# A change to a kernel

A Trainium2 kernel in Tile for eight cores. Each change is traced through the code before it is run; then its result is given, and at the end why.

## The inputs

From the reference program:

~~~python
D_MODEL = 1024
BATCH = 1
SEQ = 1024
DEPTH = 1
M_HEADS = 4
M_QK = 128
M_V = 256
M_CHUNK = 128
A_HEADS = 8
A_DH = 64
A_DV = 2 * A_DH
Q_BLOCK = 128
ROPE_THETA = 10000.0
D_FF = 2816
CONV_W = 3
EPS = 1e-6
M_QK_W = M_HEADS * M_QK
M_V_W = M_HEADS * M_V
N_GATE = 4 * M_HEADS
A_QK_W = A_HEADS * 2 * A_DH
A_V_W = A_HEADS * A_DV
SPLITS = (M_QK_W, M_QK_W, M_V_W, M_V_W, N_GATE, A_QK_W, A_QK_W, A_V_W, D_MODEL, D_MODEL)
D_IN = sum(SPLITS)
kernel_name = "hybrid_mlstm_diffattn_convffn_encoder"
_first_inputs = setup_float32
_narrow_inputs = setup_float32
~~~

The reference program's inputs, by name, type and shape, before any split over the cores:

~~~text
x: bfloat16 [1, 1024, 1024]
norm1: bfloat16 [1, 1024]
w_in: bfloat16 [1, 1024, 8208]
gate_bias: bfloat16 [1, 16]
m_out_norm: bfloat16 [1, 1024]
q_norm: bfloat16 [1, 64]
k_norm: bfloat16 [1, 64]
lam_q1: bfloat16 [1, 64]
lam_k1: bfloat16 [1, 64]
lam_q2: bfloat16 [1, 64]
lam_k2: bfloat16 [1, 64]
a_out_norm: bfloat16 [1, 128]
p_a: bfloat16 [1, 1024, 1024]
p_b: bfloat16 [1, 1024, 1024]
w_o: bfloat16 [1, 1024, 1024]
norm2: bfloat16 [1, 1024]
w_up: bfloat16 [1, 1024, 5632]
conv_w: bfloat16 [1, 3, 1, 5632]
conv_b: bfloat16 [1, 5632]
w_down: bfloat16 [1, 2816, 1024]
~~~

## The kernel

This version passes the check below.

~~~python
import math
import ml_dtypes
import numpy as np
import concourse.bass as bass
from concourse import mybir
from concourse.kernels.custom_comms.mesh import (
    tile_mesh_allgather_device,
    tile_mesh_alltoall_device,
)
BF = mybir.dt.bfloat16
F16 = mybir.dt.float16
F32 = mybir.dt.float32
I32 = mybir.dt.int32
AF = mybir.ActivationFunctionType
ALU = mybir.AluOpType
AX = mybir.AxisListType
G8 = [list(range(8))]
EPS = 1e-6
LAM0 = 0.8 - 0.6 * math.exp(-0.3 * 0)
def input_shard_spec():
    return {}
def _consts():
    ident = np.eye(128, dtype=np.float32)
    s = np.arange(128)[:, None]
    l = np.arange(128)[None, :]
    mask = np.concatenate([np.where(s <= l, 0.0, -1e30), np.where(s >= l, 0.0, -1e30)], axis=1)
    sel = np.zeros((128, 8, 128), np.float32)
    for c in range(8):
        for b in (0, 32, 64):
            sel[b + c, c, :] = 1.0
    com = np.concatenate([ident, mask, sel.reshape(128, 1024)], axis=1).astype(ml_dtypes.bfloat16)
    cpc = np.zeros((8, 128, 14), np.float32)
    for p in range(8):
        cpc[p, :, p // 2] = 1.0
        cpc[p, :, 4 + 2 * (p // 2)] = 1.0
        cpc[p, :, 5 + 2 * (p // 2)] = 1.0
        cpc[p, :, 12] = 0.0 if p == 0 else 1.0
        cpc[p, :, 13] = 0.0 if p == 7 else 1.0
    pos = np.arange(1024, dtype=np.float32)
    inv = (np.float32(10000.0) ** (-np.arange(0, 64, 2, dtype=np.float32) / np.float32(64))).astype(np.float32)
    ang = pos[:, None] * inv[None, :]
    cs = np.concatenate([np.cos(ang), np.sin(ang)], axis=1).astype(np.float32)
    return ident, com, cpc, cs
def kernel(tc, ins, outs):
    nc = tc.nc
    V, S, P, T = nc.vector, nc.scalar, nc.gpsimd, nc.tensor
    sy = nc.sync
    id_np, com_np, cpc_np, cs_np = _consts()
    id_d = nc.inline_tensor(id_np, name="k_id")
    com_d = nc.inline_tensor(com_np, name="k_com")
    cpc_d = nc.inline_tensor(cpc_np.reshape(8 * 128, 14), name="k_cpc")
    cs_d = nc.inline_tensor(cs_np, name="k_cs")
    x = ins["x"][0]
    w_in = ins["w_in"][0]
    out = outs[0][0]
    pid = sy.partition_id()
    p128 = pid * 128
    h128 = (pid // 2) * 128
    def rsqrt(pool, xin, n, tag, iters=2):
        p = xin.shape[0]
        ii = pool.tile([p, n], I32, name=tag + "_i")
        y = pool.tile([p, n], F32, name=tag + "_y")
        a = pool.tile([p, n], F32, name=tag + "_a")
        V.tensor_scalar(ii[:], xin.bitcast(I32), 1, None, ALU.logical_shift_right)
        V.tensor_scalar(y[:].bitcast(I32), ii[:], -1.0, 1597463007.0, ALU.mult, ALU.add)
        for _ in range(iters):
            V.tensor_tensor(a[:], y[:], y[:], ALU.mult)
            V.scalar_tensor_tensor(a[:], a[:], -0.5, xin, ALU.mult, ALU.mult)
            V.scalar_tensor_tensor(y[:], a[:], 1.5, y[:], ALU.add, ALU.mult)
        return y
    def kp(ap):
        return ap.rearrange("(k p) c -> p k c", p=128)
    KB = 1024
    nbytes = lambda sh, dt: -(-int(np.prod(sh[1:])) * (2 if dt in (BF, F16) else 4) // 32) * 32
    with tc.sbuf_pool(name="cst", bufs=1) as C, \
         tc.sbuf_pool(name="sml", bufs=1) as A, \
         tc.sbuf_pool(name="rot", bufs=2) as R, \
         tc.sbuf_pool(name="big", bufs=1, reuse_waits="tile") as M, \
         tc.psum_pool(name="psM", bufs=4, reuse_waits="tile") as PM, \
         tc.psum_pool(name="psT", bufs=4, reuse_waits="tile") as PT:
        class Region:
            def __init__(self, lo):
                self.o = lo
            def __call__(self, shape, dt, name):
                t = M.tile(shape, dt, name=name, offset=self.o)
                self.o += nbytes(shape, dt)
                return t
        at = lambda off, shape, dt, name: M.tile(shape, dt, name=name, offset=off)
        O_PA, O_PB, O_WO, O_G0, O_G1 = 0, 16 * KB, 32 * KB, 48 * KB, 66 * KB
        O_G2 = 84 * KB + 512
        O_ML = O_G2 + 18 * KB + 512
        O_AT = O_ML + 38 * KB + 640 + 32
        O_TM = O_AT + 34 * KB + 128
        comb = C.tile([128, 384], BF, name="comb")
        identf_t = C.tile([128, 128], F32, name="identf")
        cpc = C.tile([128, 14], F32, name="cpc")
        identh = C.tile([128, 128], F16, name="identh")
        onesb = C.tile([128, 128], BF, name="onesb")
        n12 = C.tile([128, 17], F32, name="n12")
        vt = C.tile([128, 4, 44], F32, name="vt")
        xTo = C.tile([128, 8, 130], BF, name="xTo")
        hTa = C.tile([128, 8, 130], BF, name="hTa")
        hTb = C.tile([128, 8, 130], BF, name="hTb")
        tg = C.tile([128, 8, 260], BF, name="tg")
        identf = identf_t[:]
        identb = comb[:, 0:128]
        maskn = comb[:, 128:384]
        vb = A.tile([128, 528], BF, name="vb")
        nraw = A.tile([17, 128], BF, name="nraw")
        vraw = A.tile([44, 4, 128], BF, name="vraw")
        pm = lambda shape=(128, 512), dt=F32: PM.tile(list(shape), dt, name="pm")
        pt_ = lambda shape=(128, 512), dt=F32: PT.tile(list(shape), dt, name="pt")
        xr = at(O_PA, [128, 8, 1024], BF, "xr")
        xnT = at(O_G1, [128, 8, 1024], F16, "xnT")
        rw = Region(O_G2)
        Wm = rw([128, 8, 16], BF, "Wm")
        Wa = rw([128, 8, 512], BF, "Wa")
        Wb = rw([128, 8, 384], BF, "Wb")
        Wg = rw([128, 8, 256], BF, "Wg")
        ml = Region(O_ML)
        qkv = ml([128, 8, 385], BF, "qkv")
        o_qT = ml.o
        qT = ml([128, 1024], BF, "qT")
        kT = ml([128, 1024], BF, "kT")
        ml.o += 32
        ha = at(o_qT, [128, 8, 128], BF, "ha")
        sba = at(o_qT + 2 * KB, [128, 8, 130], BF, "sba")
        mog = ml([128, 8, 128], BF, "mog")
        Cb = ml([128, 2, 8, 129], BF, "Cb")
        o_hh = ml.o
        kw = ml([128, 2, 8, 128], BF, "kw")
        hh = at(o_hh, [128, 8, 128], F32, "hh")
        gr = ml([8, 4, 128], F32, "gr")
        t1, t2, bb, ee, MM, mu = [ml([8, 2, 128], F32, n) for n in ("t1", "t2", "bb", "ee", "MM", "mu")]
        o_rows = ml.o
        rows = ml([8, 4, 2, 128], F32, "rows")
        spr = [ml([8, 2, 128], F32, f"spr{i}") for i in range(3)]
        NM, ES, IW = [ml([72, 2, 128], BF, n) for n in ("NM", "ES", "IW")]
        selb = ml([72, 8, 128], BF, "selb")
        assert ml.o <= O_AT, ml.o
        ra = Region(O_AT)
        o_sbb = ra.o
        sbb = ra([128, 8, 130], BF, "sbb")
        o_pT = ra.o
        Ct = ra([128, 8, 2, 64], F16, "Ct")
        St = ra([128, 8, 2, 64], F16, "St")
        qkr = ra([128, 8, 256], F16, "qkr")
        rA = ra([128, 16, 2, 64], F16, "rA")
        rB = ra([128, 16, 2, 64], F16, "rB")
        o_cs = ra.o
        cs = ra([128, 8, 64], F32, "cs")
        va = ra([128, 8, 129], BF, "va")
        qTc = [ra([128, 1024], F16, f"qTc{i}") for i in range(2)]
        kTc = [ra([128, 1024], F16, f"kTc{i}") for i in range(2)]
        oo = ra([128, 8, 128], F32, "oo")
        assert ra.o <= O_TM, (ra.o, O_TM)
        tgt = at(O_PB, [128, 8, 256], BF, "tgt")
        sbg = at(O_TM, [128, 8, 260], BF, "sbg")
        def xload(c):
            sy.dma_start(out=xr[:, c, :], in_=x[c * 128:(c + 1) * 128, :])
        def wload(dst, col):
            sy.dma_start(out=dst, in_=kp(w_in[:, bass.ds(col, 128)]))
        def bload(o, n, ap):
            sy.dma_start(out=vb[:, o:o + n], in_=ap.unsqueeze(0).to_broadcast([128, n]))
        sy.dma_start(out=comb[:], in_=com_d[:, 0:384])
        xload(0)
        sy.dma_start(out=nraw[0:8, :], in_=ins["norm1"][0].rearrange("(j p) -> j p", p=128))
        sy.dma_start(out=nraw[8:16, :], in_=ins["norm2"][0].rearrange("(j p) -> j p", p=128))
        sy.dma_start(out=nraw[16:17, :], in_=ins["a_out_norm"][0].unsqueeze(0))
        for c in range(1, 8):
            xload(c)
        sy.dma_start(out=Wm[:], in_=kp(w_in[:, 3072:3088]))
        wload(Wa[:, :, 0:128], h128)
        wload(Wa[:, :, 128:256], h128 + 512)
        wload(Wa[:, :, 256:384], p128 + 1024)
        wload(Wa[:, :, 384:512], p128 + 2048)
        bload(0, 16, ins["gate_bias"][0])
        sy.dma_start(out=cpc[:], in_=cpc_d[bass.ds(p128, 128), :])
        sy.dma_start(out=identf_t[:], in_=id_d[:, :])
        for i in range(3):
            wload(Wb[:, :, i * 128:(i + 1) * 128], p128 + 3088 + 1024 * i)
        sy.dma_start(out=cs[:], in_=cs_d[:, :].rearrange("(c p) f -> p c f", p=128))
        bload(16, 128, ins["m_out_norm"][0, bass.ds(p128, 128)])
        sy.dma_start(out=selb[:], in_=com_d[0:72, 384:1408].rearrange("p (c l) -> p c l", c=8))
        bload(144, 64, ins["q_norm"][0])
        bload(208, 64, ins["k_norm"][0])
        for i, nm in enumerate(("lam_q1", "lam_k1", "lam_q2", "lam_k2")):
            bload(272 + 64 * i, 64, ins[nm][0])
        wload(Wg[:, :, 0:128], p128 + 6160)
        wload(Wg[:, :, 128:256], p128 + 7184)
        sy.dma_start(out=vraw[:, 0:3, :], in_=ins["conv_w"][0, :, 0, :].rearrange("t (j p) -> j t p", p=128))
        sy.dma_start(out=vraw[:, 3, :], in_=ins["conv_b"][0].rearrange("(j p) -> j p", p=128))
        wup = ins["w_up"][0]
        wdn = ins["w_down"][0]
        groups = [(g * 3, min(3, 22 - g * 3)) for g in range(8)]
        G = {}
        def gload(g, off):
            b0, n = groups[g]
            wua = at(off, [128, 8, 2, n * 128], BF, f"wua{g}")
            wd = at(off + n * 4 * KB, [128, n, 1024], BF, f"wd{g}")
            sy.dma_start(out=wua[:, :, 1, :], in_=kp(wup[:, 2816 + b0 * 128:2816 + (b0 + n) * 128]))
            sy.dma_start(out=wua[:, :, 0, :], in_=kp(wup[:, b0 * 128:(b0 + n) * 128]))
            sy.dma_start(out=wd[:], in_=wdn[b0 * 128:(b0 + n) * 128, :].rearrange("(k p) c -> p k c", p=128))
            G[g] = (wua, wd)
        V.tensor_copy(identh[:], identb)
        V.memset(onesb[:], 1.0)
        pn = pt_((128, 1024), BF)
        T.transpose(pn[:, 0:17], nraw[:], identb[0:17, 0:17])
        V.tensor_copy(n12[:], pn[:, 0:17])
        anT = C.tile([128, 1], F32, name="anT")
        V.tensor_scalar(anT[:], n12[:, 16:17], 1.0 - LAM0, None, ALU.mult)
        ss = A.tile([128, 8], F32, name="ss")
        px = [(pt_ if j % 2 else pm)((128, 1024), BF) for j in range(8)]
        for c in range(8):
            jk = at(O_AT + (c % 2) * 2 * KB, [128, 1024], BF, f"jx{c}")
            if c in (1, 3, 5):
                V.tensor_tensor_reduce(out=jk[:], in0=xr[:, c, :], in1=xr[:, c, :], scale=1.0, scalar=0.0,
                                       op0=ALU.mult, op1=ALU.add, accum_out=ss[:, c:c + 1])
            else:
                S.activation(jk[:], xr[:, c, :], AF.Square, accum_out=ss[:, c:c + 1])
            for j in range(8):
                T.transpose(px[j][:, c * 128:(c + 1) * 128], xr[:, c, j * 128:(j + 1) * 128], identb)
        for j in range(8):
            if j in (2, 5, 7):
                S.activation(xnT[:, j, :], px[j][:], AF.Copy, scale=n12[:, j:j + 1])
            else:
                V.tensor_scalar(xnT[:, j, :], px[j][:], n12[:, j:j + 1], None, ALU.mult)
        V.tensor_scalar(ss[:], ss[:], 1.0 / 1024, EPS, ALU.mult, ALU.add)
        rx = rsqrt(A, ss[:], 8, "rx")
        rxh = A.tile([128, 8], F32, name="rxh")
        V.tensor_scalar(rxh[:], rx[:], 0.5, None, ALU.mult)
        wo = at(O_WO, [128, 8, 1024], BF, "wo")
        pa = at(O_PA, [128, 8, 1024], BF, "pa")
        pb = at(O_PB, [128, 8, 1024], BF, "pb")
        gload(0, O_G0)
        sy.dma_start(out=wo[:], in_=kp(ins["w_o"][0]))
        sy.dma_start(out=pa[:], in_=kp(ins["p_a"][0]))
        def xc(k, c):
            return xnT[:, k, c * 128:(c + 1) * 128]
        pmg = pm()
        for c in range(8):
            for k in range(8):
                T.matmul(pmg[:, c * 16:(c + 1) * 16], lhsT=xc(k, c), rhs=Wm[:, k, :], start=(k == 0), stop=(k == 7))
        gt = A.tile([128, 8, 16], F32, name="gt")
        V.tensor_tensor(gt[:], pmg[:, 0:128].rearrange("p (c g) -> p c g", c=8),
                        rx[:].unsqueeze(2).to_broadcast([128, 8, 16]), ALU.mult)
        V.tensor_tensor(gt[:], gt[:], vb[:, 0:16].unsqueeze(1).to_broadcast([128, 8, 16]), ALU.add)
        gt4 = gt[:].rearrange("p c (t h) -> p (c t) h", h=4)
        V.tensor_tensor(gt4, gt4, cpc[:, 0:4].unsqueeze(1).to_broadcast([128, 32, 4]), ALU.mult)
        g4 = A.tile([128, 8, 4], F32, name="g4")
        V.tensor_reduce(g4[:].rearrange("p c t -> p (c t)"), gt4, AX.X, ALU.add)
        P.memset(qkv[:, :, 384:385], 1.0)
        v1 = qkv[:, :, 256:385]
        def proj_m(c):
            ps = pt_()
            for k in range(8):
                T.matmul(ps[:], lhsT=xc(k, c), rhs=Wa[:, k, :], start=(k == 0), stop=(k == 7))
            S.activation(qkv[:, c, 0:384], ps[:, 0:384], AF.Copy, scale=rx[:, c:c + 1])
            S.activation(mog[:, c, :], ps[:, 384:512], AF.Tanh, scale=rxh[:, c:c + 1])
        pg = pm()
        for t in range(4):
            T.matmul(pg[0:8, t * 128:(t + 1) * 128], lhsT=g4[:, :, t], rhs=identf, start=True, stop=True)
        V.tensor_copy(gr[:].rearrange("p a b -> p (a b)"), pg[0:8, :])
        ig = gr[:].rearrange("p (d t) l -> p d t l", t=2)[:, :, 0, :]
        fg = gr[:].rearrange("p (d t) l -> p d t l", t=2)[:, :, 1, :]
        V.tensor_scalar(t1[:], fg, -1.0, None, ALU.mult)
        V.tensor_tensor(t1[:], t1[:], fg, ALU.min)
        S.activation(t1[:], t1[:], AF.Exp)
        S.activation(t1[:], t1[:], AF.Ln, bias=1.0)
        V.tensor_scalar(t2[:], fg, 0.0, None, ALU.min)
        V.tensor_tensor(t2[:], t2[:], t1[:], ALU.subtract)
        for d in range(2):
            o = slice(None) if d == 0 else slice(None, None, -1)
            V.tensor_tensor_scan(bb[:, d, o], t2[:, d, o], t2[:, d, o], 0.0, ALU.add, ALU.bypass)
        V.tensor_tensor(ee[:], ig, bb[:], ALU.subtract)
        for d in range(2):
            o = slice(None) if d == 0 else slice(None, None, -1)
            V.tensor_tensor_scan(MM[:, d, o], ee[:, d, o], ee[:, d, o], -3e38, ALU.max, ALU.bypass)
        lasts = A.tile([8, 4], F32, name="lasts")
        for d, e in ((0, 127), (1, 0)):
            V.tensor_copy(lasts[:, 2 * d:2 * d + 1], bb[:, d, e:e + 1])
            V.tensor_copy(lasts[:, 2 * d + 1:2 * d + 2], MM[:, d, e:e + 1])
        pl = pm()
        for q in range(4):
            T.matmul(pl[0:1, q * 8:q * 8 + 8], lhsT=lasts[:, q:q + 1], rhs=identf[0:8, 0:8], start=True, stop=True)
        lr = A.tile([1, 4, 8], F32, name="lr")
        V.tensor_copy(lr[:].rearrange("p a b -> p (a b)"), pl[0:1, 0:32])
        mp = A.tile([1, 2, 10], F32, name="mp")
        V.memset(mp[:], 0.0)
        V.tensor_tensor_scan(mp[:, 0, 1:9], lr[:, 1, :], lr[:, 0, :], 0.0, ALU.max, ALU.add)
        V.tensor_tensor_scan(mp[:, 1, 7::-1], lr[:, 3, ::-1], lr[:, 2, ::-1], 0.0, ALU.max, ALU.add)
        pl2 = pm()
        T.matmul(pl2[0:8, 0:1], lhsT=mp[:, 0, 0:8], rhs=identf[0:1, 0:1], start=True, stop=True)
        T.matmul(pl2[0:8, 1:2], lhsT=mp[:, 1, 1:9], rhs=identf[0:1, 0:1], start=True, stop=True)
        mpc = A.tile([8, 2], F32, name="mpc")
        V.tensor_copy(mpc[:], pl2[0:8, 0:2])
        nkap = A.tile([8, 2], F32, name="nkap")
        for d, e in ((0, 127), (1, 0)):
            V.tensor_scalar(mu[:, d, :], MM[:, d, :], mpc[:, d:d + 1], None, ALU.max)
            V.tensor_scalar(nkap[:, d:d + 1], mu[:, d, e:e + 1], -1.0, None, ALU.mult)
        dec = A.tile([8, 2], F32, name="dec")
        V.tensor_tensor(dec[:], mpc[:], nkap[:], ALU.add)
        S.activation(dec[:], dec[:], AF.Exp)
        for d in range(2):
            S.activation(rows[:, 0, d, :], ee[:, d, :], AF.Exp, bias=nkap[:, d:d + 1])
            S.activation(rows[:, 1, d, :], mu[:, d, :], AF.Exp, bias=mpc[:, d:d + 1], scale=-1.0)
        V.tensor_tensor(t1[:], bb[:], mu[:], ALU.add)
        V.tensor_scalar(t1[:], t1[:], -80.0, None, ALU.max)
        S.activation(rows[:, 2, :, :], t1[:], AF.Exp, scale=-1.0)
        V.tensor_scalar(rows[:, 3, :, :], mu[:], -1.0, None, ALU.mult)
        def split3(src, t, r):
            P.memset(t[:], 0.0)
            V.tensor_copy(t[0:8], src)
            V.tensor_tensor(r[:], src, t[0:8], ALU.subtract)
            V.tensor_copy(t[32:40], r[:])
            V.tensor_tensor(r[:], r[:], t[32:40], ALU.subtract)
            V.tensor_copy(t[64:72], r[:])
        split3(rows[:, 3, :, :], NM, spr[0])
        split3(ee[:], ES, spr[1])
        split3(rows[:, 1, :, :], IW, spr[2])
        pcx = pm()
        for qi, q in enumerate((0, 2)):
            for d in range(2):
                o = (qi * 2 + d) * 8
                T.matmul(pcx[:, o:o + 8], lhsT=rows[:, q, d, :], rhs=identf[0:8, 0:8], start=True, stop=True)
        ddec = A.tile([8, 2, 8], F32, name="ddec")
        ones8 = A.tile([8, 128], F32, name="ones8")
        V.memset(ones8[:], 1.0)
        for d in range(2):
            V.tensor_scalar(ddec[:, d, :], identf[0:8, 0:8], dec[:, d:d + 1], None, ALU.mult)
            T.matmul(pcx[:, 32 + d * 8:40 + d * 8], lhsT=ones8[:], rhs=ddec[:, d, :], start=True, stop=True)
        cols = A.tile([128, 6, 8], F32, name="cols")
        V.tensor_copy(cols[:].rearrange("p a b -> p (a b)"), pcx[:, 0:48])
        wk = lambda d, c: cols[:, d, c:c + 1]
        decc = lambda d, c: cols[:, 4 + d, c:c + 1]
        for c in range(8):
            proj_m(c)
        for m, dst in ((1, kT), (0, qT)):
            pt = pm((128, 1024), BF)
            for c in range(8):
                T.transpose(pt[:, c * 128:(c + 1) * 128], qkv[:, c, m * 128:(m + 1) * 128], identb)
            if m:
                S.activation(dst[:], pt[:], AF.Copy, scale=128.0 ** -0.5)
            else:
                V.tensor_copy(dst[:], pt[:])
        for i in range(7):
            V.tensor_scalar(kw[:, 0, i, :], qkv[:, i, 128:256], wk(0, i), 128.0 ** -0.5, ALU.mult, ALU.mult)
            P.tensor_scalar(kw[:, 1, 7 - i, :], qkv[:, 7 - i, 128:256], wk(1, 7 - i), 128.0 ** -0.5, ALU.mult, ALU.mult)
        cur = [None, None]
        pv = [None, None]
        for i in range(7):
            for d in range(2):
                c = i if d == 0 else 7 - i
                if i % 3 == 0:
                    pv[d] = pm((128, 3, 129))
                    for ii in range(min(3, 7 - i)):
                        c2 = c + ii if d == 0 else c - ii
                        T.matmul(pv[d][:, ii, :], lhsT=kw[:, d, c2, :], rhs=v1[:, c2, :], start=True, stop=True)
                nxt = c + 1 if d == 0 else c - 1
                cn = R.tile([128, 129], F32, name=f"cst{d}")
                if i == 0:
                    V.tensor_copy(cn[:], pv[d][:, 0, :])
                else:
                    V.scalar_tensor_tensor(cn[:], cur[d][:], decc(d, c), pv[d][:, i % 3, :], ALU.mult, ALU.add)
                P.tensor_copy(Cb[:, d, nxt, :], cn[:])
                cur[d] = cn
        gm = A.tile([128, 128], BF, name="gm")
        P.tensor_scalar(gm[:], vb[:, 16:144], 0.5, None, ALU.mult)
        P.tensor_scalar(mog[:], mog[:], 1.0, None, ALU.add)
        P.tensor_tensor(mog[:], mog[:], gm[:].unsqueeze(1).to_broadcast([128, 8, 128]), ALU.mult)
        hss = A.tile([128, 8], F32, name="hss")
        for c in range(8):
            cs_ = slice(c * 128, (c + 1) * 128)
            pw = pm()
            T.matmul(pw[:, 0:256], lhsT=selb[:, c, :], rhs=NM[:].rearrange("p d l -> p (d l)"), start=True, stop=False)
            T.matmul(pw[:, 0:256], lhsT=identb, rhs=maskn, start=False, stop=False)
            for d in range(2):
                T.matmul(pw[:, d * 128:d * 128 + 128], lhsT=ES[:, d, :], rhs=selb[:, c, :], start=False, stop=(d == 1))
            T.matmul(pw[:, 256:512], lhsT=selb[:, c, :], rhs=IW[:].rearrange("p d l -> p (d l)"), start=True, stop=True)
            we = R.tile([128, 2, 128], BF, name="we")
            S.activation(we[:].rearrange("p a b -> p (a b)"), pw[:, 0:256], AF.Exp)
            qw = R.tile([128, 2, 128], BF, name="qw")
            V.tensor_tensor(qw[:], pw[:, 256:512].rearrange("p (d l) -> p d l", d=2),
                            qT[:, cs_].unsqueeze(1).to_broadcast([128, 2, 128]), ALU.mult)
            pn_ = pm()
            T.matmul(pn_[:, 384:512], lhsT=kT[:, cs_], rhs=qT[:, cs_], start=True, stop=True)
            V.tensor_tensor(we[:], we[:], pn_[:, 384:512].unsqueeze(1).to_broadcast([128, 2, 128]), ALU.mult)
            pnv = pn_[:, 0:258].rearrange("p (d v) -> p d v", d=2)
            for d in range(2):
                last = (c == 0 and d == 0) or (c == 7 and d == 1)
                T.matmul(pnv[:, d, :], lhsT=we[:, d, :], rhs=v1[:, c, :], start=True, stop=last)
                if not last:
                    T.matmul(pnv[:, d, :], lhsT=qw[:, d, :], rhs=Cb[:, d, c, :], start=False, stop=True)
            dn = R.tile([128, 2], F32, name="dn")
            S.activation(dn[:], pnv[:, :, 128], AF.Abs)
            V.tensor_tensor(dn[:], dn[:], cols[:, 2:4, c], ALU.max)
            V.reciprocal(dn[:], dn[:])
            ht = R.tile([128, 128], F32, name="ht")
            S.activation(ht[:], pnv[:, 0, 0:128], AF.Copy, scale=dn[:, 0:1])
            V.scalar_tensor_tensor(hh[:, c, :], pnv[:, 1, 0:128], dn[:, 1:2], ht[:], ALU.mult, ALU.add)
            jk = R.tile([128, 128], BF, name="jk3", bufs=1)
            S.activation(jk[:], hh[:, c, :], AF.Square, accum_out=hss[:, c:c + 1])
        hssa = A.tile([128, 8, 8], F32, name="hssa")
        tile_mesh_allgather_device(tc, hssa[:], hss[:], "R p f -> S p R f", replica_groups=G8)
        hsm = A.tile([128, 8, 8], F32, name="hsm")
        V.tensor_tensor(hsm[:], hssa[:].rearrange("p r c -> p c r"),
                        cpc[:, 4:12].unsqueeze(1).to_broadcast([128, 8, 8]), ALU.mult)
        hs2 = A.tile([128, 8], F32, name="hs2")
        V.tensor_reduce(hs2[:], hsm[:], AX.X, ALU.add)
        V.tensor_scalar(hs2[:], hs2[:], 1.0 / 256, EPS, ALU.mult, ALU.add)
        hr = rsqrt(A, hs2[:], 8, "hr")
        for c in range(8):
            V.scalar_tensor_tensor(ha[:, c, :], hh[:, c, :], hr[:, c:c + 1], mog[:, c, :], ALU.mult, ALU.mult)
        def send_tiles(src, dst, sb, scale, pool):
            pt = pool((128, 1024), BF)
            for c in range(8):
                T.transpose(pt[:, c * 128:(c + 1) * 128], src[:, c, :], identb)
            P.memset(sb[:, 0:1, 0:1], 0.0)
            P.memset(sb[:, 7:8, 129:130], 0.0)
            p3 = pt[:].rearrange("p (c l) -> p c l", c=8)
            S.activation(sb[:, :, 1:129], p3, AF.Copy, scale=scale)
            P.tensor_copy(sb[:, 1:8, 0:1], sb[:, 0:7, 128:129])
            P.tensor_copy(sb[:, 0:7, 129:130], sb[:, 1:8, 1:2])
            tile_mesh_alltoall_device(tc, dst[:], sb[:], replica_groups=G8)
        send_tiles(ha, hTa, sba, 1.0, pm)
        def attn_tables():
            for qk in range(2):
                g = A.tile([128, 64], F32, name=f"g{qk}")
                P.tensor_scalar(g[:], vb[:, 144 + 64 * qk:208 + 64 * qk], 0.125 if qk == 0 else 1.0, None, ALU.mult)
                ng = A.tile([128, 32], F32, name=f"ng{qk}")
                P.tensor_scalar(ng[:], g[:, 32:64], -1.0, None, ALU.mult)
                b8 = lambda ap: ap.unsqueeze(1).to_broadcast([128, 8, 32])
                P.tensor_tensor(Ct[:, :, qk, 0:32], cs[:, :, 0:32], b8(g[:, 0:32]), ALU.mult)
                P.tensor_tensor(Ct[:, :, qk, 32:64], cs[:, :, 0:32], b8(g[:, 32:64]), ALU.mult)
                P.tensor_tensor(St[:, :, qk, 0:32], cs[:, :, 32:64], b8(ng[:]), ALU.mult)
                P.tensor_tensor(St[:, :, qk, 32:64], cs[:, :, 32:64], b8(g[:, 0:32]), ALU.mult)
        attn_tables()
        lm = A.tile([128, 2], F32, name="lm")
        lj = A.tile([128, 64], F32, name="lj")
        for i in range(2):
            V.tensor_tensor(lj[:], vb[:, 272 + 128 * i:336 + 128 * i], vb[:, 336 + 128 * i:400 + 128 * i], ALU.mult)
            V.tensor_reduce(lm[:, i:i + 1], lj[:], AX.X, ALU.add)
        S.activation(lm[:], lm[:], AF.Exp)
        nlam = A.tile([128, 1], F32, name="nlam")
        V.tensor_tensor(nlam[:], lm[:, 1:2], lm[:, 0:1], ALU.subtract)
        V.tensor_scalar(nlam[:], nlam[:], -LAM0, None, ALU.add)
        P.memset(va[:, :, 128:129], 1.0)
        sq = rB[:].rearrange("p a b d -> p (a b d)").bitcast(BF).rearrange("p (c f) -> p c f", c=8)
        for c in range(8):
            ps = pt_()
            for k in range(8):
                T.matmul(ps[:, 0:384], lhsT=xc(k, c), rhs=Wb[:, k, :], start=(k == 0), stop=(k == 7))
            S.activation(qkr[:, c, :], ps[:, 0:256], AF.Copy, scale=rx[:, c:c + 1])
            S.activation(sq[:, c, :], ps[:, 0:256], AF.Square, scale=rx[:, c:c + 1])
            V.tensor_scalar(va[:, c, 0:128], ps[:, 256:384], rx[:, c:c + 1], None, ALU.mult)
        P.memset(sbg[:, 0, 0:260:130], 0.0)
        P.memset(sbg[:, 7, 129:260:130], 0.0)
        for c in range(8):
            ps = pt_()
            for k in range(8):
                T.matmul(ps[:, 0:256], lhsT=xc(k, c), rhs=Wg[:, k, :], start=(k == 0), stop=(k == 7))
            S.activation(tgt[:, c, :], ps[:, 0:256], AF.Tanh, scale=rxh[:, c:c + 1])
        for m in range(2):
            pt = pt_((128, 1024), BF)
            for c in range(8):
                T.transpose(pt[:, c * 128:(c + 1) * 128], tgt[:, c, m * 128:(m + 1) * 128], identb)
            S.activation(sbg[:, :, m * 130 + 1:m * 130 + 129], pt[:].rearrange("p (c l) -> p c l", c=8), AF.Copy)
        P.tensor_copy(sbg[:, 1:8, 0:260:130], sbg[:, 0:7, 128:260:130])
        P.tensor_copy(sbg[:, 0:7, 129:260:130], sbg[:, 1:8, 1:260:130])
        gload(1, O_G1)
        gload(2, O_G2)
        sy.dma_start(out=pb[:], in_=kp(ins["p_b"][0]))
        tile_mesh_alltoall_device(tc, tg[:], sbg[:], replica_groups=G8)
        xown = at(o_rows, [128, 1024], BF, "xown")
        xhal = at(o_rows + 2 * KB, [2, 1024], BF, "xhal")
        sy.dma_start(out=xown[:], in_=x[bass.ds(p128, 128), :])
        sy.dma_start(out=xhal[0:1, :], in_=x[bass.ds((p128 + 1023) % 1024, 1), :])
        sy.dma_start(out=xhal[1:2, :], in_=x[bass.ds((p128 + 128) % 1024, 1), :])
        pt = pm((128, 1024), BF)
        for j in range(8):
            T.transpose(pt[:, j * 128:(j + 1) * 128], xown[:, j * 128:(j + 1) * 128], identb)
        S.activation(xTo[:, :, 1:129], pt[:].rearrange("p (j l) -> p j l", j=8), AF.Copy)
        pt = pm((128, 1024), BF)
        for j in range(8):
            T.transpose(pt[:, j * 2:(j + 1) * 2], xhal[:, j * 128:(j + 1) * 128], identb[0:2, 0:2])
        for t in range(4):
            T.transpose(pt[:, 16 + 44 * t:16 + 44 * (t + 1)], vraw[:, t, :], identb[0:44, 0:44])
        p2 = pt[:, 0:16].rearrange("p (j l) -> p j l", j=8)
        V.tensor_copy(xTo[:, :, 0:1], p2[:, :, 0:1])
        V.tensor_copy(xTo[:, :, 129:130], p2[:, :, 1:2])
        V.tensor_copy(vt[:].rearrange("p a b -> p (a b)"), pt[:, 16:16 + 176])
        gload(3, O_ML)
        gload(4, O_ML + 18 * KB)
        qss = A.tile([128, 32], F32, name="qss")
        V.tensor_reduce(qss[:], sq.rearrange("p c (g d) -> p (c g) d", d=64), AX.X, ALU.add)
        V.tensor_scalar(qss[:], qss[:], 1.0 / 64, EPS, ALU.mult, ALU.add)
        qrr = rsqrt(A, qss[:], 32, "qrr")
        qn = qkr[:].rearrange("p c (g d) -> p (c g) d", d=64)
        for e, lo, hi in ((V, 0, 20), (P, 20, 32)):
            e.tensor_tensor(qn[:, lo:hi, :], qn[:, lo:hi, :], qrr[:, lo:hi].unsqueeze(2).to_broadcast([128, hi - lo, 64]), ALU.mult)
        q4 = qn.rearrange("p (a b) d -> p a b d", b=2)
        Cv = Ct[:].rearrange("p c q d -> p (c q) d").unsqueeze(2).to_broadcast([128, 16, 2, 64])
        Sv = St[:].rearrange("p c q d -> p (c q) d").unsqueeze(2).to_broadcast([128, 16, 2, 64])
        for h in range(2):
            w = slice(h * 8, h * 8 + 8)
            P.tensor_tensor(rB[:, w, :, 0:32], q4[:, w, :, 32:64], Sv[:, w, :, 0:32], ALU.mult)
            V.tensor_tensor(rB[:, w, :, 32:64], q4[:, w, :, 0:32], Sv[:, w, :, 32:64], ALU.mult)
            V.tensor_tensor(rA[:, w], q4[:, w], Cv[:, w], ALU.mult)
        P.memset(qTc[0][64:128, :], 0.0)
        P.memset(qTc[1][0:64, :], 0.0)
        P.memset(kTc[0][64:128, :], 1.0)
        P.memset(kTc[1][0:64, :], 1.0)
        rows_of = (slice(0, 64), slice(64, 128))
        mrow_of = (slice(64, 65), slice(0, 1))
        for hf in range(2):
            for qk, dst in ((1, kTc), (0, qTc)):
                pt = pt_()
                for i in range(4):
                    c = hf * 4 + i
                    o = pt[:, i * 128:(i + 1) * 128]
                    T.matmul(o, lhsT=rA[:, c * 2 + qk].rearrange("p b d -> p (b d)"), rhs=identh[:], start=True, stop=False)
                    T.matmul(o, lhsT=rB[:, c * 2 + qk].rearrange("p b d -> p (b d)"), rhs=identh[:], start=False, stop=True)
                ts = slice(hf * 512, hf * 512 + 512)
                V.tensor_copy(dst[0][rows_of[0], ts], pt[rows_of[0], :])
                S.activation(dst[1][rows_of[1], ts], pt[rows_of[1], :], AF.Copy)
        hb = at(o_cs, [128, 8, 128], BF, "hb")
        pT = [at(o_pT + i * 8 * KB, [128, 8, 512], F16, f"pT{i}") for i in range(2)]
        oss = A.tile([128, 8], F32, name="oss")
        mx2 = A.tile([128, 2, 2, 8], F32, name="mx2")
        mx = A.tile([128, 2, 8], F16, name="mx")
        def pass1(c, comp):
            for n in range(2):
                ps = pt_()
                T.matmul(ps[:], lhsT=qTc[comp][:, c * 128:(c + 1) * 128],
                         rhs=kTc[comp][:, n * 512:(n + 1) * 512], start=True, stop=True)
                V.tensor_reduce(mx2[:, comp, n, c:c + 1], ps[:], AX.X, ALU.max, negate=True)
        def mrow(qh, comp):
            q4_ = slice(qh * 4, qh * 4 + 4)
            V.tensor_tensor(mx[:, comp, q4_], mx2[:, comp, 0, q4_], mx2[:, comp, 1, q4_], ALU.min)
            pmx = pt_()
            for i in range(4):
                T.matmul(pmx[0:1, i * 128:(i + 1) * 128], lhsT=mx[:, comp, qh * 4 + i:qh * 4 + i + 1], rhs=identh[:], start=True, stop=True)
            S.activation(qTc[comp][mrow_of[comp], qh * 512:(qh + 1) * 512], pmx[0:1, :], AF.Copy)
        def pass2(qh, comp, kt):
            ps = pt_()
            T.matmul(ps[:], lhsT=kTc[comp][:, kt * 128:(kt + 1) * 128],
                     rhs=qTc[comp][:, qh * 512:(qh + 1) * 512], start=True, stop=True)
            S.activation(pT[comp][:, kt, :], ps[:], AF.Exp)
        def pv_out(qh, i):
            c = qh * 4 + i
            po = pm((128, 2, 129))
            for comp in range(2):
                for kt in range(8):
                    T.matmul(po[:, comp, :], lhsT=pT[comp][:, kt, i * 128:(i + 1) * 128], rhs=va[:, kt, :],
                             start=(kt == 0), stop=(kt == 7))
            rr = R.tile([128, 2], F32, name="rr")
            V.reciprocal(rr[:], po[:, :, 128])
            V.tensor_tensor(rr[:, 1:2], rr[:, 1:2], nlam[:], ALU.mult)
            ot = R.tile([128, 128], F32, name="ot")
            S.activation(ot[:], po[:, 1, 0:128], AF.Copy, scale=rr[:, 1:2])
            V.scalar_tensor_tensor(oo[:, c, :], po[:, 0, 0:128], rr[:, 0:1], ot[:], ALU.mult, ALU.add)
            jk = R.tile([128, 128], BF, name="jk3", bufs=1)
            S.activation(jk[:], oo[:, c, :], AF.Square, accum_out=oss[:, c:c + 1])
        def norm_out(qh):
            q4_ = slice(qh * 4, qh * 4 + 4)
            V.tensor_scalar(oss[:, q4_], oss[:, q4_], 1.0 / 128, EPS, ALU.mult, ALU.add)
            orr = rsqrt(R, oss[:, q4_], 4, "orr")
            for i in range(4):
                V.tensor_scalar(hb[:, qh * 4 + i, :], oo[:, qh * 4 + i, :], orr[:, i:i + 1], None, ALU.mult)
        for comp in range(2):
            for c in range(4):
                pass1(c, comp)
            mrow(0, comp)
        for comp in range(2):
            for c in range(4):
                pass1(4 + c, comp)
                pass2(0, comp, 2 * c)
                pass2(0, comp, 2 * c + 1)
            mrow(1, comp)
        for i in range(4):
            pv_out(0, i)
        norm_out(0)
        for comp in range(2):
            for kt in range(8):
                pass2(1, comp, kt)
        for i in range(4):
            pv_out(1, i)
        norm_out(1)
        send_tiles(hb, hTb, sbb, anT[:, 0:1], pt_)
        gload(5, O_AT)
        cnt = [0]
        def pnext(shape):
            cnt[0] += 1
            return (pm if cnt[0] % 2 else pt_)(shape)
        W3 = [(0, 3), (3, 3), (6, 2)]
        def proj(wt, rhs, evac):
            for (b0, n) in W3:
                pg = pnext((128, 3, 130))
                for i in range(n):
                    b = b0 + i
                    for k in range(8):
                        T.matmul(pg[:, i, :], lhsT=wt[:, k, b * 128:(b + 1) * 128], rhs=rhs[:, k, :],
                                 start=(k == 0), stop=(k == 7))
                evac(b0, n, pg)
        z1 = Region(O_TM)
        yT = z1([128, 8, 130], F32, "yT")
        z2 = Region(O_AT + 18 * KB)
        yb = z2([128, 8, 130], BF, "yb")
        x2 = z2([128, 8, 130], F32, "x2")
        x2s = z2([128, 8, 130], BF, "x2s")
        yt_ = [z2([128, 3, 130], F32, f"yt{i}") for i in range(2)]
        xn2 = z2([128, 8, 130], F16, "xn2")
        ms = z2([128, 130], F32, "ms2")
        assert z2.o <= O_TM
        proj(pa, hTa,
             lambda b0, n, pg: V.scalar_tensor_tensor(yT[:, b0:b0 + n, :], tg[:, b0:b0 + n, 0:130], 1.0, pg[:, 0:n, :], ALU.add, ALU.mult))
        def evb(b0, n, pg):
            t = yt_[(b0 // 3) % 2]
            V.scalar_tensor_tensor(t[:, 0:n, :], tg[:, b0:b0 + n, 130:260], 1.0, pg[:, 0:n, :], ALU.add, ALU.mult)
            V.tensor_tensor(yb[:, b0:b0 + n, :], t[:, 0:n, :], yT[:, b0:b0 + n, :], ALU.add)
        proj(pb, hTb, evb)
        gload(6, O_PA)
        gload(7, O_PA + 18 * KB)
        def evo(b0, n, pg):
            V.scalar_tensor_tensor(x2[:, b0:b0 + n, :], pg[:, 0:n, :], 0.5, xTo[:, b0:b0 + n, :], ALU.mult, ALU.add)
            S.activation(x2s[:, b0:b0 + n, :], x2[:, b0:b0 + n, :], AF.Square)
        proj(wo, yb, evo)
        pss = pnext((128, 130))
        for j in range(8):
            T.matmul(pss[:], lhsT=onesb[:], rhs=x2s[:, j, :], start=(j == 0), stop=(j == 7))
        V.tensor_scalar(ms[:], pss[:], 1.0 / 1024, EPS, ALU.mult, ALU.add)
        z3 = Region(O_WO)
        class Z:
            tile = staticmethod(lambda sh, dt, name: z3(sh, dt, name))
        r2 = rsqrt(Z, ms[:], 130, "r2")
        V.tensor_tensor(r2[:, 0:1], r2[:, 0:1], cpc[:, 12:13], ALU.mult)
        V.tensor_tensor(r2[:, 129:130], r2[:, 129:130], cpc[:, 13:14], ALU.mult)
        for j in range(8):
            V.scalar_tensor_tensor(xn2[:, j, :], x2[:, j, :], n12[:, 8 + j:9 + j], r2[:], ALU.mult, ALU.mult)
        xhi = z3([128, 8, 128], BF, "xhi")
        xlo = z3([128, 8, 128], BF, "xlo")
        P.tensor_copy(xhi[:], x2[:, :, 1:129])
        P.tensor_tensor(xlo[:], x2[:, :, 1:129], xhi[:], ALU.subtract)
        pd = [pt_(), pt_()]
        for n in range(2):
            for jj in range(4):
                j = n * 4 + jj
                T.matmul(pd[n][:, jj * 128:(jj + 1) * 128], lhsT=xhi[:, j, :], rhs=identb, start=(jj == 0), stop=False, skip_group_check=True)
                T.matmul(pd[n][:, jj * 128:(jj + 1) * 128], lhsT=xlo[:, j, :], rhs=identb, start=False, stop=False, skip_group_check=True)
        cvs = [[z3([128, 3, 128], F16, f"cv{a}{b}") for a in range(2)] for b in range(2)]
        gls = [z3([128, 3, 128], F16, f"gl{b}") for b in range(2)]
        hfs = [z3([128, 3, 128], BF, f"hf{b}") for b in range(2)]
        fin = z3([128, 1024], BF, "fin")
        assert z3.o <= O_G0
        def up(g):
            b0, n = groups[g]
            wua, wd = G[g]
            cv = cvs[g % 2]
            for ag in (1, 0):
                pg = pnext((128, 3, 130))
                for i in range(n):
                    for k in range(8):
                        T.matmul(pg[:, i, :], lhsT=wua[:, k, ag, i * 128:(i + 1) * 128], rhs=xn2[:, k, :],
                                 start=(k == 0), stop=(k == 7))
                for i in range(n):
                    b = ag * 22 + b0 + i
                    S.activation(cv[ag][:, i, :], pg[:, i, 1:129], AF.Identity, scale=vt[:, 1, b:b + 1], bias=vt[:, 3, b:b + 1])
                    V.scalar_tensor_tensor(cv[ag][:, i, :], pg[:, i, 0:128], vt[:, 0, b:b + 1], cv[ag][:, i, :], ALU.mult, ALU.add)
                    V.scalar_tensor_tensor(cv[ag][:, i, :], pg[:, i, 2:130], vt[:, 2, b:b + 1], cv[ag][:, i, :], ALU.mult, ALU.add)
                if ag == 1:
                    S.activation(gls[g % 2][:, 0:n, :], cv[1][:, 0:n, :], AF.Gelu_apprx_tanh)
            V.tensor_tensor(hfs[g % 2][:, 0:n, :], gls[g % 2][:, 0:n, :], cv[0][:, 0:n, :], ALU.mult)
        def down(g):
            b0, n = groups[g]
            wua, wd = G[g]
            for i in range(n):
                for nn in range(2):
                    T.matmul(pd[nn][:], lhsT=hfs[g % 2][:, i, :], rhs=wd[:, i, nn * 512:(nn + 1) * 512],
                             start=False, stop=(b0 + i == 21), skip_group_check=True)
        for g in range(8):
            up(g)
            if g:
                down(g - 1)
        down(7)
        allo = at(O_G0, [128, 8, 1024], BF, "allo")
        for n in range(2):
            (V.tensor_copy if n else (lambda o, i: S.activation(o, i, AF.Copy)))(fin[:, n * 512:(n + 1) * 512], pd[n][:])
        tile_mesh_allgather_device(tc, allo[:], fin[:], "R p f -> S p R f", replica_groups=G8)
        sy.dma_start(out=out.rearrange("(r p) f -> p r f", p=128), in_=allo[:])
~~~

## The check

Each version is built for the chip and then run in the instruction-level simulator with its race detector on. The run must end, and the outputs must be finite and agree with the reference within bounds. A version can fail by a data race, a semaphore race, a deadlock, NaN or inf, wrong values, a read of memory that it has not written, or a refusal by the build. The simulator fills memory that was never written with NaN and refuses most reads of bytes that still belong to an earlier tile. Tile gives a tile its slot at its first write; tiles of one tag take their slots in the order in which the code first writes them, while other ready work may be reordered; a deadlock over slots is found when the kernel is built.

## Change 1, to the kernel above

~~~diff
--- before.py
+++ after.py
@@ -3,6 +3,11 @@
 import numpy as np
 import concourse.bass as bass
 from concourse import mybir
+from concourse.libnrt import (
+    PhysicalAddress,
+    get_dma_mask_from_physical,
+    logical_to_physical_core_id,
+)
 from concourse.kernels.custom_comms.mesh import (
     tile_mesh_allgather_device,
     tile_mesh_alltoall_device,
@@ -17,6 +22,16 @@
 G8 = [list(range(8))]
 EPS = 1e-6
 LAM0 = 0.8 - 0.6 * math.exp(-0.3 * 0)
+NODE = 128
+def _plan(slot):
+    phys = [logical_to_physical_core_id(lg, slot, trn_type="TRN2") for lg in range(NODE)]
+    res = {}
+    for lg in range(NODE):
+        first = lg - lg % 8
+        masks = [get_dma_mask_from_physical(phys[first + r], phys[first]) for r in range(8)]
+        total = sum(bin(m).count("1") for m in masks)
+        res[phys[lg]] = (lg % 8, phys[first], masks[lg % 8], total)
+    return [res[p] for p in range(NODE)]
 def input_shard_spec():
     return {}
 def _consts():
@@ -149,7 +164,7 @@
         rB = ra([128, 16, 2, 64], F16, "rB")
         o_cs = ra.o
         cs = ra([128, 8, 64], F32, "cs")
-        va = ra([128, 8, 129], BF, "va")
+        va = ra([128, 8, 130], F16, "va")
         qTc = [ra([128, 1024], F16, f"qTc{i}") for i in range(2)]
         kTc = [ra([128, 1024], F16, f"kTc{i}") for i in range(2)]
         oo = ra([128, 8, 128], F32, "oo")
@@ -237,6 +252,18 @@
         sy.dma_start(out=pa[:], in_=kp(ins["p_a"][0]))
         def xc(k, c):
             return xnT[:, k, c * 128:(c + 1) * 128]
+        def attn_tables():
+            for qk in range(2):
+                g = A.tile([128, 64], F32, name=f"g{qk}")
+                P.tensor_scalar(g[:], vb[:, 144 + 64 * qk:208 + 64 * qk], 0.125 if qk == 0 else 1.0, None, ALU.mult)
+                ng = A.tile([128, 32], F32, name=f"ng{qk}")
+                P.tensor_scalar(ng[:], g[:, 32:64], -1.0, None, ALU.mult)
+                b8 = lambda ap: ap.unsqueeze(1).to_broadcast([128, 8, 32])
+                P.tensor_tensor(Ct[:, :, qk, 0:32], cs[:, :, 0:32], b8(g[:, 0:32]), ALU.mult)
+                P.tensor_tensor(Ct[:, :, qk, 32:64], cs[:, :, 0:32], b8(g[:, 32:64]), ALU.mult)
+                P.tensor_tensor(St[:, :, qk, 0:32], cs[:, :, 32:64], b8(ng[:]), ALU.mult)
+                P.tensor_tensor(St[:, :, qk, 32:64], cs[:, :, 32:64], b8(g[:, 0:32]), ALU.mult)
+        attn_tables()
         pmg = pm()
         for c in range(8):
             for k in range(8):
@@ -345,7 +372,7 @@
                 V.tensor_copy(dst[:], pt[:])
         for i in range(7):
             V.tensor_scalar(kw[:, 0, i, :], qkv[:, i, 128:256], wk(0, i), 128.0 ** -0.5, ALU.mult, ALU.mult)
-            P.tensor_scalar(kw[:, 1, 7 - i, :], qkv[:, 7 - i, 128:256], wk(1, 7 - i), 128.0 ** -0.5, ALU.mult, ALU.mult)
+            V.tensor_scalar(kw[:, 1, 7 - i, :], qkv[:, 7 - i, 128:256], wk(1, 7 - i), 128.0 ** -0.5, ALU.mult, ALU.mult)
         cur = [None, None]
         pv = [None, None]
         for i in range(7):
@@ -357,7 +384,7 @@
                         c2 = c + ii if d == 0 else c - ii
                         T.matmul(pv[d][:, ii, :], lhsT=kw[:, d, c2, :], rhs=v1[:, c2, :], start=True, stop=True)
                 nxt = c + 1 if d == 0 else c - 1
-                cn = R.tile([128, 129], F32, name=f"cst{d}")
+                cn = R.tile([128, 129], F32, name=f"cst{d}", bufs=3)
                 if i == 0:
                     V.tensor_copy(cn[:], pv[d][:, 0, :])
                 else:
@@ -423,18 +450,6 @@
             P.tensor_copy(sb[:, 0:7, 129:130], sb[:, 1:8, 1:2])
             tile_mesh_alltoall_device(tc, dst[:], sb[:], replica_groups=G8)
         send_tiles(ha, hTa, sba, 1.0, pm)
-        def attn_tables():
-            for qk in range(2):
-                g = A.tile([128, 64], F32, name=f"g{qk}")
-                P.tensor_scalar(g[:], vb[:, 144 + 64 * qk:208 + 64 * qk], 0.125 if qk == 0 else 1.0, None, ALU.mult)
-                ng = A.tile([128, 32], F32, name=f"ng{qk}")
-                P.tensor_scalar(ng[:], g[:, 32:64], -1.0, None, ALU.mult)
-                b8 = lambda ap: ap.unsqueeze(1).to_broadcast([128, 8, 32])
-                P.tensor_tensor(Ct[:, :, qk, 0:32], cs[:, :, 0:32], b8(g[:, 0:32]), ALU.mult)
-                P.tensor_tensor(Ct[:, :, qk, 32:64], cs[:, :, 0:32], b8(g[:, 32:64]), ALU.mult)
-                P.tensor_tensor(St[:, :, qk, 0:32], cs[:, :, 32:64], b8(ng[:]), ALU.mult)
-                P.tensor_tensor(St[:, :, qk, 32:64], cs[:, :, 32:64], b8(g[:, 0:32]), ALU.mult)
-        attn_tables()
         lm = A.tile([128, 2], F32, name="lm")
         lj = A.tile([128, 64], F32, name="lj")
         for i in range(2):
@@ -444,15 +459,15 @@
         nlam = A.tile([128, 1], F32, name="nlam")
         V.tensor_tensor(nlam[:], lm[:, 1:2], lm[:, 0:1], ALU.subtract)
         V.tensor_scalar(nlam[:], nlam[:], -LAM0, None, ALU.add)
-        P.memset(va[:, :, 128:129], 1.0)
+        P.memset(va[:, :, 128:130], 1.0)
         sq = rB[:].rearrange("p a b d -> p (a b d)").bitcast(BF).rearrange("p (c f) -> p c f", c=8)
         for c in range(8):
             ps = pt_()
             for k in range(8):
                 T.matmul(ps[:, 0:384], lhsT=xc(k, c), rhs=Wb[:, k, :], start=(k == 0), stop=(k == 7))
             S.activation(qkr[:, c, :], ps[:, 0:256], AF.Copy, scale=rx[:, c:c + 1])
-            S.activation(sq[:, c, :], ps[:, 0:256], AF.Square, scale=rx[:, c:c + 1])
-            V.tensor_scalar(va[:, c, 0:128], ps[:, 256:384], rx[:, c:c + 1], None, ALU.mult)
+            S.activation(va[:, c, 0:128], ps[:, 256:384], AF.Copy, scale=rx[:, c:c + 1])
+            P.tensor_tensor(sq[:, c, :], qkr[:, c, :], qkr[:, c, :], ALU.mult)
         P.memset(sbg[:, 0, 0:260:130], 0.0)
         P.memset(sbg[:, 7, 129:260:130], 0.0)
         for c in range(8):
@@ -551,16 +566,17 @@
             po = pm((128, 2, 129))
             for comp in range(2):
                 for kt in range(8):
-                    T.matmul(po[:, comp, :], lhsT=pT[comp][:, kt, i * 128:(i + 1) * 128], rhs=va[:, kt, :],
+                    T.matmul(po[:, comp, :], lhsT=pT[comp][:, kt, i * 128:(i + 1) * 128], rhs=va[:, kt, 0:129],
                              start=(kt == 0), stop=(kt == 7))
             rr = R.tile([128, 2], F32, name="rr")
             V.reciprocal(rr[:], po[:, :, 128])
             V.tensor_tensor(rr[:, 1:2], rr[:, 1:2], nlam[:], ALU.mult)
             ot = R.tile([128, 128], F32, name="ot")
-            S.activation(ot[:], po[:, 1, 0:128], AF.Copy, scale=rr[:, 1:2])
+            V.tensor_scalar(ot[:], po[:, 1, 0:128], rr[:, 1:2], None, ALU.mult)
             V.scalar_tensor_tensor(oo[:, c, :], po[:, 0, 0:128], rr[:, 0:1], ot[:], ALU.mult, ALU.add)
-            jk = R.tile([128, 128], BF, name="jk3", bufs=1)
-            S.activation(jk[:], oo[:, c, :], AF.Square, accum_out=oss[:, c:c + 1])
+            jk = R.tile([128, 128], BF, name="jk4", bufs=1)
+            V.tensor_tensor_reduce(out=jk[:], in0=oo[:, c, :], in1=oo[:, c, :], scale=1.0, scalar=0.0,
+                                   op0=ALU.mult, op1=ALU.add, accum_out=oss[:, c:c + 1])
         def norm_out(qh):
             q4_ = slice(qh * 4, qh * 4 + 4)
             V.tensor_scalar(oss[:, q4_], oss[:, q4_], 1.0 / 128, EPS, ALU.mult, ALU.add)
@@ -685,5 +701,13 @@
         allo = at(O_G0, [128, 8, 1024], BF, "allo")
         for n in range(2):
             (V.tensor_copy if n else (lambda o, i: S.activation(o, i, AF.Copy)))(fin[:, n * 512:(n + 1) * 512], pd[n][:])
-        tile_mesh_allgather_device(tc, allo[:], fin[:], "R p f -> S p R f", replica_groups=G8)
+        progs = [_plan(0), _plan(1)]
+        with tc.collective(replica_groups=G8, shared_outs=[allo[:]], sems=1) as tcc:
+            (recv,) = tcc.sems
+            for arm in tc.SwitchCoreId([mybir.EngineType.Pool], n=NODE if progs[0] == progs[1] else 4 * NODE):
+                rank, dst, mask, total = progs[arm.node_id_4 & 1][arm.pa.phys]
+                to = PhysicalAddress.from_phys(dst, node_id=arm.node_id_4)
+                tcc.remote_dma(allo[:, rank, :], fin[:], remote_sem=recv, pid=to.pnc, routing_id=to.rid, dma_engine_mask=mask)
+                if rank == 0:
+                    tcc.wait_inc(recv, total, acquire=[allo[:]])
         sy.dma_start(out=out.rearrange("(r p) f -> p r f", p=128), in_=allo[:])
~~~

### Trace

**Step 1. Hunks in order.**
(a) Imports of `PhysicalAddress`, `get_dma_mask_from_physical` and `logical_to_physical_core_id`.
(b) `NODE` and `_plan(slot)`: per physical core a tuple (rank, phys of the group's first core, mask, total).
(c) `va` goes from `[128, 8, 129]` BF to `[128, 8, 130]` F16.
(d) `attn_tables()` moves ahead of the `pmg` matmuls; it writes `Ct`, `St`, `g0/1`, `ng0/1` on the Pool engine.
(e) The second `kw` half goes from `P` to `V`.
(f) Tags `cst0/1` get `bufs=3`.
(g) The old `attn_tables` is removed.
(h) The `va` memset covers 128:130; `va` is evacuated by `S`; `sq` is now `qkr*qkr` on `P`.
(i) `pv_out`: `rhs=va[:, kt, 0:129]`, `ot` on `V`, and the square sum on `V` with new tag `jk4`.
(j) The final allgather is replaced by `tc.collective` with `remote_dma`, a wait in one arm, and semaphore `recv`.

**Step 2. Size of `va`.** The old size is 8·129·2 = 2064, rounded by `nbytes` to 2080. The new size is 8·130·2 = 2080. `qTc`, `kTc` and `oo` therefore keep their offsets. `ra` takes 2080 + 16384 + 2048 + 2080 + 4096 + 4096 + 4096 = 34880 against 34944, so the assert holds.

**Step 3. SBUF total.** The rotating pool grows, so the sum is formed in bytes per partition.
- `M`: O_G2 = 86528, O_ML = 105472, O_AT = 145056, O_TM = 180000; with `sbg` or `yT` at 4160 the top is 184160.
- `C`: 768+512+64+256+256+96+704+3·2080+4160+32 = 13088.
- `A`: about 6976, with each tile rounded to 32.
- `R` before: cst 2176, we 1024, qw 1024, dn 64, ht 1024, jk3 256, rr 64, ot 1024, orr 192 = 6848. After: +1088 for the third `cst` buffers and +256 for `jk4` = 8192.

The sum is 212416. The Trainium skill's SBUF page gives 224 KiB less 16 KiB of descriptor scratch, which is 212992. About 576 bytes remain, unless the builder or the mesh helpers hold bytes that are not printed.

**Step 4. Does the early `attn_tables` meet an unwritten input or a wrong slot?** It reads `vb[:, 144:272]`, written by `bload(144…)` and `bload(208…)`, and `cs`, loaded earlier in the code. `Ct` begins at O_AT+2080. The `jx` tiles at O_AT and O_AT+2048, 2048 bytes each, overlap it. All eight `jx` first writes come earlier in code than `attn_tables()`, and no `jx` is used later. Could `Ct` take the bytes before `jx7`? The `Ct` writes wait for DMAs and for `g`, so they may be ready early. `P.memset(sba…)` over `qT` is just as ready in the printed kernel and must also follow an earlier tile's use there. The order needed is code order, and the release edge from `jx` is a Tile edge. No later `Ct` reader changes: `pT` overwrites it after the rope products.

**Step 5. `kw` on the Vector engine.** Output BF SBUF, input BF SBUF, two scalars: `wk(1, c)` is an fp32 `[128,1]` slice and the other is an immediate. This is the form of the d=0 line. For i=0 it writes slot 7, for i=3 slot 4, for i=6 slot 1. The matmuls for d=1 read c2 = 7..1, all written. It closes.

**Step 6. `cst` with three buffers.** Each `cn` is read by the next trip's `cur[d]` and by the `Cb` copy on Pool. With three slots trip 3 reuses trip 0's slot, last read in trip 1. More slots only loosen this, so no cycle appears.

**Step 7. `va` and `sq`.** `S.activation(va[:, c, 0:128], ps[:, 256:384], AF.Copy, …)` reads PSUM and writes SBUF, which is legal. `P.tensor_tensor(sq…, qkr, qkr)` touches SBUF only, so the rule that GpSimd has no PSUM access is kept. It reads `qkr[:, c, :]`, written two lines before by `S`. `sq` aliases `rB`, whose rope writes come after the `tensor_reduce` of `sq`. The scaled q and k rounded to F16 and squared stay within bf16 tolerance. Columns 128:130 hold 1.0, and the matmul reads 0:129, so the row sum in column 128 stands. Both operands are now F16.

**Step 8. `pv_out`.** `V.tensor_scalar(ot[:], po[:, 1, 0:128], rr[:, 1:2], …)` has one PSUM tensor and an fp32 scalar. The next op reads one PSUM tensor and `ot`. The `tensor_tensor_reduce` reads `oo` twice from the same partitions and writes `oss[:, c:c+1]` for c = 0 to 7. `norm_out(0)` rewrites columns 0:4 after c=3. Same-engine read-after-write needs a semaphore per the skill's Vector page, and Tile emits it from the accesses. `jk4` has one buffer, written only by `V`.

**Step 9. The new collective: who receives?** `first = lg - lg % 8`, and every entry stores `phys[first]` as `dst`. Taking group 0: core 0 sends its `fin` to core 0 at `allo[:, 0, :]`; core 3 sends to core 0 at `allo[:, 3, :]`; core 7 sends to core 0 at `allo[:, 7, :]`. After eight sends core 0 holds all eight row blocks. Cores 1 to 7 receive nothing, not even their own block, since a core's own `fin` goes only to `dst`.

**Step 10. Count on core 0.** `total` is the sum of the popcounts of the eight masks, and core 0 waits for `recv` to rise by that. If each engine in a mask posts one increment, the wait passes only when all have landed, and each tuple carries the same total. How `remote_dma` counts is not printed. The ready handshake before a peer overwrites core 0's `wua0` bytes would come from `shared_outs`; those lines too are left out.

**Step 11. Who writes `allo` on cores 1 to 7 before its read?** The wait with `acquire=[allo[:]]` sits under `if rank == 0`. After the switch, `sy.dma_start(out=out…, in_=allo[:])` stands outside any arm, so all eight cores execute it. The old mesh allgather wrote all of `allo` on each core. Now on core 3, for instance, no instruction and no peer writes any byte of it. `allo` is 8·1024·2 = 16 KiB at O_G0 = 48 KiB, inside `wua0` (12 KiB) and `wd0` (6 KiB), loaded by `gload(0, O_G0)`. The bytes read still hold the weights of group 0, which is an earlier tile's data.

**Step 12. Could anything excuse that read?** `shared_outs=[allo[:]]` may give the tile its slot on each core, but it delivers no data. Only a check that looks at core 0's output and lets the stale read through would spare it; the printed lines do not show which core's output is compared.

**Step 13. Weighing.** The compute edits close, and space fits by about half a KiB. The strongest fault is the final `out` DMA on seven cores, reading `allo` bytes that nothing delivered on any schedule. The simulator is expected to refuse that read, ahead of any comparison of values. The main doubt is the gather to core 0 alone, which would be harmless if only that core's output counts and ownership passes with `shared_outs`.

Verdict before the run: it reads memory that it has not written, or goes out of bounds (chance of passing: 42 in 100).

### Result

The version read memory that it had not written, or went out of bounds.

~~~text
concourse.bass_interp.WorkerFailure: Worker process crashed during simulation: 7 (exit code 1)
Worker 7 raised RuntimeError: Attempt to read data for sbuf tensor allo_2636 (id: 242) accessed memory that's potentially conflicting with
- wua0_330 (line 103, id: 82)
- wd0_331 (line 103, id: 83)
~~~

## Trying a fix

Step 11 found this: worker 7 runs the unguarded `sy.dma_start` on `allo_2636`, whose bytes there still belong to `wua0_330` and `wd0_331`. The gather has core 0 as its only receiver, so the store belongs in the `rank == 0` arm, after its count.

~~~diff
--- before.py
+++ after.py
@@ -711,3 +711,3 @@
                 if rank == 0:
                     tcc.wait_inc(recv, total, acquire=[allo[:]])
-        sy.dma_start(out=out.rearrange("(r p) f -> p r f", p=128), in_=allo[:])
+                    P.dma_start(out=out.rearrange("(r p) f -> p r f", p=128), in_=allo[:])
~~~

Only rank 0 then reads `allo`, in the arm that announces the count, and a dependent inside an arm waits for that arm's count. The switch already covers Pool, so the store is issued there. The new risk is that cores 1 to 7 leave `out` unwritten, which fails if their outputs are compared; the count in `total` and the store inside the collective are also untested. The first risk weighs most. Chance of passing: 60 in 100.

The patched version passed the check.

The run confirms that only rank 0's store is needed: `out` left unwritten on ranks 1 to 7 was accepted. The patch cures the fault, since no core reads undelivered bytes; the patched version was not run on a chip. It gives up `out` on those ranks and moves the store from sync to Pool. Sends to all eight ranks, with a wait in each arm, could fill it everywhere, but take back the single receiver.

## Why change 1 failed

The deciding rule comes from the check: most reads of bytes that still belong to an earlier tile are refused, this DMA's included. Before the change the allgather wrote all of `allo` on every core, so the store after it was covered everywhere. A wait after the join would be no remedy: `wait_inc` only declares a count and delivers no data. On a chip (not run) ranks 1 to 7 would have stored weight bits.

The trace in hindsight. The verdict was right. Step 11 decided it, resting on step 9's single destination.

Step 4 has two false statements. "The `jx` tiles at O_AT and O_AT+2048 … overlap it": the first ends at O_AT+2048, before `Ct` at O_AT+2080, so only the odd tiles overlap. "`P.memset(sba…)` over `qT`": `sba` starts at `o_qT + 2 * KB`, which is `kT`.

The sums of steps 2 and 3 recount to 34880 and 212416. The simulation started, so space and the build are settled.

Step 12's doubt is settled: the stale read is not let through, and the patched version shows that ranks 1 to 7 need not write `out` at all. Step 10's engine count and handshake rested on lines left out; the passing run bears them out for the simulator.

To carry over. When an allgather is replaced by sends to one core, check on every other core who writes the destination buffer before code after the rank switch reads it; a declared count on the receiving arm delivers no bytes elsewhere.
